# A change to a kernel

A Trainium2 kernel in Tile. Each change is traced through the code before it is run; then its result is given, and at the end why.

## The inputs

From the reference program:

~~~python
D_MODEL = 1024
BATCH = 1
SEQ = 512
DEPTH = 1
DEC_BATCH = 1
DEC_SEQ = 1024
PAST_LEN = 128
HEAD_DIM = 64
N_Q_HEADS = 8
N_KV_HEADS = 2
GROUP = N_Q_HEADS // N_KV_HEADS
ATTN_W = N_Q_HEADS * HEAD_DIM
KV_W = N_KV_HEADS * HEAD_DIM
POOL_WINDOWS = (2, 4, 8, 16)
POOL_CH = 128
POOL_W = POOL_CH * len(POOL_WINDOWS)
MIX_W = ATTN_W + POOL_W
IN_W = ATTN_W + 2 * KV_W + POOL_W
D_FF = 4 * D_MODEL
PLE_DIM = 256
GRID_W = 64
ROPE_THETA = 10000.0
ROPE_PAIRS = HEAD_DIM // 4
Q_BLOCK = 128
EPS = 1e-6
kernel_name = "hybrid_gqa_pool_encoder"
_drawn_inputs = setup_inputs
def setup_inputs(seed: int = 0) -> dict:
    key = jax.random.key(seed)
    ks = jax.random.split(key, 20)
    f32 = jnp.float32
    def nrm(k, shape, scale):
        return jax.random.normal(k, shape, f32) * scale
    def gain(k, shape):
        return 1.0 + 0.05 * jax.random.normal(k, shape, f32)
    return {
        "x_prompt": nrm(ks[0], (BATCH, SEQ, D_MODEL), 1.0),
        "x_sample": nrm(ks[1], (DEC_BATCH, DEC_SEQ, D_MODEL), 1.0),
        "p_prompt": nrm(ks[2], (DEPTH, BATCH, SEQ, PLE_DIM), 1.0),
        "p_sample": nrm(ks[3], (DEPTH, DEC_BATCH, DEC_SEQ, PLE_DIM), 1.0),
        "norm_mix_g": gain(ks[4], (DEPTH, D_MODEL)),
        "w_in": nrm(ks[5], (DEPTH, D_MODEL, IN_W), D_MODEL ** -0.5),
        "q_norm_g": gain(ks[6], (DEPTH, HEAD_DIM)),
        "k_norm_g": gain(ks[7], (DEPTH, HEAD_DIM)),
        "w_pool": nrm(ks[8], (DEPTH, len(POOL_WINDOWS), POOL_CH, POOL_CH), POOL_CH ** -0.5),
        "pool_scale": gain(ks[9], (DEPTH, POOL_W)),
        "w_out": nrm(ks[10], (DEPTH, MIX_W, D_MODEL), MIX_W ** -0.5),
        "norm_mlp_g": gain(ks[11], (DEPTH, D_MODEL)),
        "w_up": nrm(ks[12], (DEPTH, D_MODEL, D_FF), D_MODEL ** -0.5),
        "w_down": nrm(ks[13], (DEPTH, D_FF, D_MODEL), D_FF ** -0.5),
        "norm_ple_g": gain(ks[14], (DEPTH, D_MODEL)),
        "w_ple_gate": nrm(ks[15], (DEPTH, D_MODEL, D_MODEL), D_MODEL ** -0.5),
        "w_ple_proj": nrm(ks[16], (DEPTH, PLE_DIM, D_MODEL), PLE_DIM ** -0.5),
        "final_norm_g": gain(ks[17], (D_MODEL,)),
    }
def setup_inputs(seed=0):
    import zlib
    import numpy as np
    out = dict(_drawn_inputs(seed))
    spreads = {}
    factors = {'q_norm_g': 8.0, 'k_norm_g': 8.0, 'norm_ple_g': 24.969}
    for name, (base, spread) in spreads.items():
        noise = np.random.default_rng([zlib.crc32(name.encode()), seed]).standard_normal(out[name].shape)
        drawn = base * np.exp(spread * noise) if base else spread * noise
        out[name] = __import__('jax').numpy.asarray(drawn.astype(out[name].dtype))
    for name, factor in factors.items():
        out[name] = (out[name] * factor).astype(out[name].dtype)
    return out
~~~

## The kernel

This version passes the check below. Parts that the changes do not touch are left out, as marked.

~~~python
import math
from collections import deque
from contextlib import ExitStack
import concourse.bass as bass
import concourse.tile as tile
from concourse import mybir
from concourse._compat import with_exitstack
F32 = mybir.dt.float32
F32R = mybir.dt.float32r
AF = mybir.ActivationFunctionType
ALU = mybir.AluOpType
AX = mybir.AxisListType
PSUM = bass.MemoryType.PSUM
DRAM = bass.MemoryType.DRAM
NOSYNC = mybir.DependencyInfo(mybir.DependencyClass.NoSync, mybir.DependencyReason.DATA)
P = 128
D = 1024
KD = D // P
EPS = 1e-6
NQ, NKV, HD = 8, 2, 64
NH = NQ + NKV
WINDOWS = (2, 4, 8, 16)
PAD = 8
SEQS = ((0, 8), (8, 4))
NT = 12
NF = 32
CH = 512
SLOT = 2 * (CH + 2 * PAD)
NSLOT = 49
@with_exitstack
def encoder_layer(ctx, tc, xT, xn, xr, pT, w1, w2, w_pool, w_out, w_up, w_down, w_gate, w_proj,
# ... lines 32 to 34 left out
    ve, sc, gp, sy = nc.vector, nc.scalar, nc.gpsimd, nc.sync
    class pe:
        @staticmethod
        def matmul(*a, **k):
            last_pe[0] = nc.tensor.matmul(*a, **k).ins
        @staticmethod
        def transpose(*a, **k):
            last_pe[0] = nc.tensor.transpose(*a, **k).ins
    def load(dst, src):
        ins = sy.dma_start(dst, src).ins
        if last_pe[0] is not None:
            tc.add_manual_dep(ins, last_pe[0].name, NOSYNC, reason="not before its turn")
    def as32(ap):
        return ap.bitcast(F32)
    def flat(ap):
        return as32(ap).rearrange("p a b -> p (a b)" if len(ap.shape) == 3 else "p a b c -> p (a b c)")
    const = ctx.enter_context(tc.tile_pool(name="const", bufs=1))
    small = ctx.enter_context(tc.tile_pool(name="small", bufs=4))
    slots = ctx.enter_context(tc.tile_pool(name="slots", bufs=NSLOT))
    dram = ctx.enter_context(tc.tile_pool(name="dram", bufs=1, space=DRAM))
    pst = ctx.enter_context(tc.tile_pool(name="pst", bufs=2, space=PSUM))
    eng = mybir.EngineType
    ctx.enter_context(tc.manual_schedule(engines={eng.PE, eng.Activation, eng.DVE, eng.Pool}))
    def slot(shape, dt, name):
        n = math.prod(shape[1:])
        full = slots.tile([P, SLOT], dt, tag="s", name=name)
        v = full[:, 0:n]
        if len(shape) == 3:
            v = v.rearrange("p (a b) -> p a b", a=shape[1])
        elif len(shape) == 4:
            v = v.rearrange("p (a b c) -> p a b c", a=shape[1], b=shape[2])
        return v
    def tp_ps(name):
        return pst.tile([P, CH], F32, tag="tp", name=name)
    def psum_tags(**tags):
        pool = tc.alloc_tile_pool(name="ps_" + "_".join(tags), bufs=1, space=PSUM, reuse_waits="tile")
        def get(tag, name):
            return pool.tile([P, tags[tag][0] * CH], F32, tag=tag, name=name, bufs=tags[tag][1])
        return get, pool.release
    mhalf = const.tile([P, NH], F32, name="mhalf")
    gp.memset(mhalf, -0.5)
    def rstd_of(ss, eps, name, n=1):
        r = small.tile([P, NH], F32, tag="rstd", name=name, bufs=6)
        gp.tensor_scalar(r[:, :n], ss[:, :n], eps, None, op0=ALU.add)
        gp.tensor_tensor(r[:, :n], r[:, :n], mhalf[:, :n], op=ALU.pow)
        return r
    def three(a, b):
        return ((a[0], b[0]), (a[0], b[1]), (a[1], b[0]))
    qs_d = [dram.tile([P, NQ * P], F32, name=f"qs_d{t}") for t in range(NT)]
    yT_d = [[dram.tile([P, D], F32, name=f"yT_d{c}_{g}") for g in range(4)] for c in range(3)]
    ps, ps_free = psum_tags(z=(3, 2))
    xt, W1, W2 = {}, {}, {}
    def load_x(t, parts=(slice(0, KD),)):
        raw = slot([P, KD, P], F32, f"xt{t}")
        for part in parts:
            load(raw[:, part], xT[t][:, part])
        return raw
    def split_x(t, raw, part=slice(0, KD)):
        if part.start == 0:
            xt[t] = [slot([P, KD, P], F32R, f"x{t}_{i}") for i in range(2)]
        hi, lo = (x[:, part] for x in xt[t])
        sc.copy(hi, raw[:, part])
        ve.tensor_tensor(lo, raw[:, part], as32(hi), op=ALU.subtract)
    def load_xn(t):
        nat = slot([P, D], F32, f"xn{t}")
        load(nat, xn[t * P:(t + 1) * P, :])
        return nat
    def stat_x(t, nat):
        ss = small.tile([P, 1], F32, tag="ss", name=f"ssx{t}")
        sc.activation(nat, nat, AF.Square, scale=1.0 / math.sqrt(D), accum_out=ss)
        rx[t] = rstd_of(ss, EPS, f"rx{t}")
    rx = {}
    w2raw = {}
    gmix_sb = const.tile([P, KD], F32, name="gmix_sb")
    def load_w(k):
        raw = slot([P, D], F32, f"w1r{k}")
        load(raw, w1[k])
        if k % 2 == 0:
            w2raw[k // 2] = slot([P, 2, 256], F32, f"w2r{k}")
            load(w2raw[k // 2], w2[k // 2])
            w2t = slot([P, 2, 2, 256], F32R, f"w2_{k}")
            W2[k], W2[k + 1] = [[w2t[:, b, i] for i in range(2)] for b in range(2)]
        W1[k] = [slot([P, D], F32R, f"w1_{k}_{i}") for i in range(2)]
        return raw, w2raw[k // 2][:, k % 2]
    def split_w(k, raws):
        g = gmix_sb[:, k:k + 1]
        for r, W in zip(raws, (W1[k], W2[k])):
            sc.activation(W[0], r, AF.Copy, scale=g)
            ve.scalar_tensor_tensor(W[1], r, g, as32(W[0]), op0=ALU.mult, op1=ALU.subtract)
    load(gmix_sb, g_mix)
    head, tail = slice(0, 2), slice(2, KD)
    x0 = load_x(0, (head,))
    raws = [load_w(0)]
    load(x0[:, tail], xT[0][:, tail])
    raws += [load_w(1)]
    x1 = load_x(1)
# ... lines 131 to 133 left out
    for k in range(1, KD):
        if k + 1 < KD:
            raws.append(load_w(k + 1))
        split_w(k, raws[k])
        if k == 1:
# ... lines 139 to 142 left out
    stat_x(1, n1)
    id_sb = const.tile([P, P], F32, name="id_sb")
    load(id_sb, ident)
    gple_sb = const.tile([P, KD], F32, name="gple_sb")
    load(gple_sb, g_ple)
    gmlp_sb = const.tile([P, KD], F32, name="gmlp_sb")
    load(gmlp_sb, g_mlp)
    gfin_sb = const.tile([P, KD], F32, name="gfin_sb")
    load(gfin_sb, g_fin)
    mean_sb = const.tile([P, 1], F32, name="mean_sb")
    gp.memset(mean_sb, 1.0 / D)
    ones_sb = const.tile([P, P], F32R, name="ones_sb")
    gp.memset(as32(ones_sb), 1.0)
    gp.tensor_scalar(ones_sb, as32(ones_sb), 1.0, 1.0, op0=ALU.mult, op1=ALU.mult)
    psc_sb = const.tile([P, 4], F32, name="psc_sb")
    load(psc_sb, p_scale)
    edge_sb = const.tile([P, 4, 2 * PAD], F32, name="edge_sb")
    load(edge_sb, edge)
    csr = slot([P, 2, 8, 32], F32, "csr")
    load(csr, cs)
    tab = {}
    for nm, g in (("q", q_g), ("k", k_g)):
        graw = small.tile([P, HD], F32, tag="graw", name=f"g{nm}", bufs=2)
        load(graw, g)
        if nm == "k":
            gp.tensor_scalar(graw, graw, 8.0, None, op0=ALU.mult)
        tb = slot([P, 2, 8, HD], F32, f"tab{nm}")
        for i in range(2):
            gp.tensor_tensor(
                tb[:, i].rearrange("p a (b c) -> p a b c", b=2),
                graw.rearrange("p (b c) -> p b c", b=2).unsqueeze(1).to_broadcast([P, 8, 2, 32]),
                csr[:, i].unsqueeze(2).to_broadcast([P, 8, 2, 32]), op=ALU.mult)
            tab[nm, i] = tb[:, i]
    def transpose4(dst, src):
        for i in range(4):
            pe.transpose(dst[:, i * P:(i + 1) * P], src[:, i * P:(i + 1) * P], id_sb)
    zs = {}
    def mm_k(t, k):
        if k == 0:
            zs[t] = ps("z", f"z{t}")
        z = zs[t]
        for i, (x_, w_) in enumerate(((0, 0), (0, 1), (1, 0))):
            st, sp = (k == 0 and i == 0), (k == KD - 1 and i == 2)
            x = xt[t][x_][:, k, :]
            pe.matmul(z[:, 0:512], x, W1[k][w_][:, 0:512], start=st, stop=sp)
            pe.matmul(z[:, 512:1024], x, W1[k][w_][:, 512:1024], start=st, stop=sp)
            pe.matmul(z[:, 1024:1280], x, W2[k][w_], start=st, stop=sp)
    ks, vs, uT = {}, {}, {}
    def start_chunk(c):
        ks[c] = [slot([P, NKV, CH], F32R, f"ks{c}_{i}") for i in range(2)]
        vs[c] = slot([P, 4, NKV, P], F32R, f"vs{c}")
    def start_u(c):
        two = [slot([P, 2, CH + 2 * PAD], F32, f"uT{c}{i}") for i in range(2)]
        uT[c] = two
        for i in range(2):
            if c != 1:
                gp.memset(two[i][:, :, 0:PAD], 0.0)
            if c != 0:
                gp.memset(two[i][:, :, PAD + CH:], 0.0)
    ev = {}
    def evac(t, s):
# ... lines 204 to 212 left out
        un, qd = s2[:, 0:512], s2[:, 512:1024].rearrange("p (h d) -> p h d", h=NQ)
        sc.activation(un, z[:, 768:1280], AF.Copy, scale=r)
        sc.activation(s1[:, 0:NH * HD], z[:, 0:NH * HD], AF.Copy, scale=r)
        vsrc = z[:, 640:768].rearrange("p (g d) -> p g d", g=NKV)
        sc.activation(vs[c][:, b, :, 0:HD], vsrc, AF.Copy, scale=r)
        ve.scalar_tensor_tensor(vs[c][:, b, :, HD:P], vsrc, r, as32(vs[c][:, b, :, 0:HD]),
                                op0=ALU.mult, op1=ALU.subtract)
        a = slot([P, NH, HD], F32, f"ra{t}")
        ve.tensor_tensor(a, qz, qz, op=ALU.mult)
        hs = small.tile([P, NH], F32, tag="hs", name=f"hs{t}", bufs=2)
        ve.tensor_reduce(hs, a, axis=AX.X, op=ALU.add)
# ... lines 224 to 227 left out
        ve.tensor_tensor(qz, qz, hr.unsqueeze(2).to_broadcast([P, NH, HD]), op=ALU.mult)
# ... lines 229 to 235 left out
        def dup(ap):
            return ap.unsqueeze(2).to_broadcast([P, NKV, 2, 32])
# ... lines 238 to 243 left out
        up = tp_ps(f"up{t}")
# ... lines 245 to 256 left out
        _, qd, kd, _ = ev.pop(t)
# ... lines 258 to 279 left out
    gp.tensor_tensor(wp[1], wpr, as32(wp[0]), op=ALU.subtract)
    def pool_window(c, g):
        w, W_ = WINDOWS[g], CH + 2 * PAD
        src = uT[c][g // 2][:, g % 2]
        ab = slot([P, 2, W_], F32, f"win{c}{g}")
        cur, oth = ab[:, 0], ab[:, 1]
        lo, hi, h = 1, W_, 1
        gp.tensor_tensor(cur[:, lo:hi], src[:, lo - 1:hi - 1], src[:, lo:hi], op=ALU.add)
        yield
        while 2 * h < w:
            lo, hi = lo + h, hi - h
            gp.tensor_tensor(oth[:, lo:hi], cur[:, lo - h:hi - h], cur[:, lo + h:hi + h], op=ALU.add)
            cur, oth, h = oth, cur, 2 * h
            yield
        for at, e, here in ((PAD, 0, c != 1), (PAD + CH - h, PAD, c != 0)):
            if here:
                gp.tensor_tensor(cur[:, at:at + h], cur[:, at:at + h], edge_sb[:, g, e:e + h], op=ALU.mult)
        dd = cur[:, PAD:PAD + CH]
        gp.tensor_scalar(dd, dd, 1.0 / w, 1.0, op0=ALU.mult, op1=ALU.mult)
        yield
        gp.tensor_tensor(dd, dd, src[:, PAD:PAD + CH], op=ALU.subtract)
        yield
        dhl = slot([P, 2, CH], F32R, f"dhl{c}{g}")
        gp.tensor_scalar(dhl[:, 0], dd, 1.0, 1.0, op0=ALU.mult, op1=ALU.mult)
        yield
        gp.tensor_tensor(dhl[:, 1], dd, as32(dhl[:, 0]), op=ALU.subtract)
        products.append((c, g, dhl))
    products, windows = [], deque()
    def pool_step():
        while windows:
            try:
                return next(windows[0])
            except StopIteration:
                windows.popleft()
                return
    def pool_product(c, g, dhl):
        py = tp_ps(f"py{c}{g}")
        for i, (w_, d_) in enumerate(three([w[:, g, :] for w in wp], [dhl[:, 0], dhl[:, 1]])):
            pe.matmul(py, w_, d_, start=i == 0, stop=i == 2)
        y = slot([P, 2, CH], F32R, f"y{c}{g}")
        sc.activation(y[:, 0], py, AF.Copy, scale=psc_sb[:, g:g + 1])
        ve.scalar_tensor_tensor(y[:, 1], py, psc_sb[:, g:g + 1], as32(y[:, 0]), op0=ALU.mult, op1=ALU.subtract)
        sy.dma_start(yT_d[c][g], flat(y))
    qsb = {}
    def load_q(t):
        qsb[t] = slot([P, NQ, P], F32R, f"qb{t}")
        load(as32(qsb[t]).rearrange("p h t -> p (h t)"), qs_d[t])
# ... lines 327 to 371 left out
    WO = {}
    hT = {}
    def load_wo(k):
        WO[k] = slot([P, D], F32, f"wor{k}")
        load(WO[k], w_out[k * P:(k + 1) * P, :])
    def split_wo(k):
        raw, WO[k] = WO[k], [slot([P, D], F32R, f"wo{k}_{i}") for i in range(2)]
        sc.copy(WO[k][0], raw)
        gp.tensor_tensor(WO[k][1], raw, as32(WO[k][0]), op=ALU.subtract)
    class Unit:
        def __init__(self, s, t, g):
            self.s, self.t, self.g = s, t, g
            self.t0, self.n = SEQS[s]
            self.nc = self.n // 4
            self.id = f"{t}_{g}"
            self.sums = small.tile([P, 4, 2], F32, tag="sums", name=f"sums{self.id}", bufs=3)
            self.pr, self.S = {}, {}
            self.o = None
            self.pt = {}
        def score(self, j):
            hq, nch = self.g * 4 + j, self.nc
            S = ps("s", f"S{self.id}{j}")
            for c in range(nch):
                for i in range(2):
                    pe.matmul(S[:, c * CH:(c + 1) * CH], qsb[self.t][:, hq, :], ks[self.t0 // 4 + c][i][:, self.g, :],
                              start=i == 0, stop=i == 1)
            nm = small.tile([P, 1], F32, tag="nm", name=f"nm{self.id}{j}")
            ve.tensor_reduce(nm, S[:, :nch * CH], axis=AX.X, op=ALU.max, negate=True)
            self.S[j] = S, nm
        def soften(self, j):
            S, nm = self.S.pop(j)
            for c in range(self.nc):
                if j % 2 == 0:
                    self.pr[j // 2, c] = slot([P, 2, CH], F32, f"pr{self.id}{j}{c}")
                sc.activation(self.pr[j // 2, c][:, j % 2], S[:, c * CH:(c + 1) * CH], AF.Exp, bias=nm,
                              accum_out=self.sums[:, j, c:c + 1])
        def norm(self, j):
            rr = small.tile([P, 1], F32, tag="rr", name=f"rr{self.id}{j}")
            if self.nc == 2:
                ve.tensor_tensor(rr, self.sums[:, j, 0:1], self.sums[:, j, 1:2], op=ALU.add)
                ve.reciprocal(rr, rr)
            else:
                ve.reciprocal(rr, self.sums[:, j, 0:1])
            for c in range(self.nc):
                p = self.pr[j // 2, c][:, j % 2]
                gp.tensor_scalar(p, p, rr, 1.0, op0=ALU.mult, op1=ALU.mult)
        def turn(self, kt):
            tp = tp_ps(f"tp{self.id}{kt}")
            c, b = kt // 4, kt % 4
            for j in range(4):
                pe.transpose(tp[:, j * P:(j + 1) * P], self.pr[j // 2, c][:, j % 2, b * P:(b + 1) * P], id_sb)
            self.pt[kt] = tp
        def split(self, kt):
            tp, self.pt[kt] = self.pt[kt], slot([P, 2, CH], F32R, f"pt{self.id}{kt}")
            sc.copy(self.pt[kt][:, 0], tp)
            ve.tensor_tensor(self.pt[kt][:, 1], tp, as32(self.pt[kt][:, 0]), op=ALU.subtract)
        def weigh(self, kt):
            if kt == 0:
                self.o = ps("acc", f"o{self.id}")
            v = vs[self.t0 // 4 + kt // 4][:, kt % 4, self.g, :]
            pt = self.pt.pop(kt)
            for i in range(2):
                pe.matmul(self.o, v, pt[:, i], start=kt == 0 and i == 0, stop=kt == self.n - 1 and i == 1)
            return kt == self.n - 1
        def finish(self):
            g, o = self.g, self.o
            ob = slot([P, D], F32, f"ob{self.id}")
            oc = ob[:, 512:768].rearrange("p (i t) -> p i t", i=2)
            sc.copy(ob[0:HD, 0:512], o[HD:P])
            ov = o.rearrange("p (i e t) -> p i e t", i=2, e=2)
            obv = ob[:, 0:512].rearrange("p (i e t) -> p i e t", i=2, e=2)
            for e in range(2):
                ve.tensor_tensor(oc[e * HD:(e + 1) * HD], ov[0:HD, :, e, :], obv[0:HD, :, e, :], op=ALU.add)
            self.oc = oc
        def join(self):
            g, oc, (p, b) = self.g, self.oc, divmod(self.t, 2)
            if p not in cat:
                cat[p] = [slot([P, 4, 2 * P], F32R, f"cat{p}_{i}") for i in range(2)]
            ch, cl = (x[:, 2 * g:2 * g + 2, b * P:(b + 1) * P] for x in cat[p])
            sc.copy(ch, oc)
            gp.tensor_tensor(cl, oc, as32(ch), op=ALU.subtract)
            if g == NKV - 1 and b == 1:
                fill.extend(heads_out(p))
    cat, yb = {}, {}
    chores = deque()
    def step(n=1):
        while n and chores:
            try:
                next(chores[0])
                n -= 1
            except StopIteration:
                chores.popleft()
    def rsqrt_rows(parts, w, dst, name):
        n = w // P
        ss = tp_ps(f"ss{name}")
        for b in range(n):
            for i, part in enumerate(parts):
                pe.matmul(ss[:, b:b + 1], part[:, b * P:(b + 1) * P], mean_sb, start=i == 0, stop=i == len(parts) - 1)
        r = small.tile([P, 4], F32, tag="rs", name=f"rs{name}", bufs=2)
        ve.tensor_scalar(r[:, :n], ss[:, :n], EPS, None, op0=ALU.add)
        gp.tensor_tensor(r[:, :n], r[:, :n], mhalf[:, :n], op=ALU.pow)
        rh = small.tile([P, 2, 4], F32R, tag="rh", name=f"rh{name}", bufs=2)
        gp.tensor_scalar(rh[:, 0, :n], r[:, :n], 1.0, 1.0, op0=ALU.mult, op1=ALU.mult)
        gp.tensor_tensor(rh[:, 1, :n], r[:, :n], as32(rh[:, 0, :n]), op=ALU.subtract)
        dg = slot([P, 2, w], F32R, f"dg{name}")
        for i, e in ((0, gp), (1, ve)):
            e.tensor_tensor(dg[:, i].rearrange("p (a b) -> p a b", a=n), id_sb.unsqueeze(1).to_broadcast([P, n, P]),
                            as32(rh[:, i, :n]).unsqueeze(2).to_broadcast([P, n, P]), op=ALU.mult)
        yield
        bc = tp_ps(f"bc{name}")
        for i in range(2):
            pe.matmul(bc[:, :w], ones_sb, dg[:, i], start=i == 0, stop=i == 1)
        sc.copy(dst, bc[:, :w])
        yield
    bcs = {}
    def stat(c, nm):
        acc = slot([P, 2, CH], F32, f"sq{nm}{c}")
        sc.activation(acc, hT[c][0], AF.Square)
        yield
        for a in range(1, 4):
            sq = slot([P, 2, CH], F32, f"sq{nm}{c}{a}")
            sc.activation(sq, hT[c][a], AF.Square)
            ve.tensor_tensor(acc, acc, sq, op=ALU.add)
            yield
        yield from rsqrt_rows([acc[:, 0], acc[:, 1]], CH, acc[:, 1], f"{nm}{c}")
        bcs[nm, c] = acc[:, 1]
    def load_pool(c):
        yb[c] = [slot([P, 2, CH], F32R, f"yb{c}{g}") for g in range(4)]
        for g in range(4):
            load(flat(yb[c][g]), yT_d[c][g])
    def load_h(c, a):
        hT.setdefault(c, {})[a] = slot([P, 2, CH], F32, f"h{c}{a}")
        load(hT[c][a], xr[c, a])
    def pool_out(c):
        st = {}
        def piece(d, q):
            def go():
                h = hT[c][d // 2][:, d % 2]
                if q == 0:
                    st[d] = ps("acc", f"pp{c}{d}")
                    if d % 2 == 0 and d < KD - 2:
                        load_h(c, d // 2 + 1)
                for g in (2 * q, 2 * q + 1):
                    ws = [w[:, d * P:(d + 1) * P] for w in WO[4 + g]]
                    for i, (w_, y_) in enumerate(three(ws, [yb[c][g][:, 0], yb[c][g][:, 1]])):
                        pe.matmul(st[d], w_, y_, start=g == 0 and i == 0, stop=g == 3 and i == 2)
                if q == 1:
                    ve.tensor_tensor(h, st[d], h, op=ALU.add)
            return go
        return [piece(d, q) for d in range(KD) for q in range(2)]
    def heads_out(p):
        c, sl = p // 2, slice(p % 2 * 2 * P, (p % 2 + 1) * 2 * P)
        def piece(d):
            def go():
                h = hT[c][d // 2][:, d % 2, sl]
                po = ps("acc", f"po{p}{d}")[:, 0:2 * P]
                for k in range(4):
                    ws = [w[:, d * P:(d + 1) * P] for w in WO[k]]
                    for i, (w_, x_) in enumerate(three(ws, [x[:, k, :] for x in cat[p]])):
                        pe.matmul(po, w_, x_, start=k == 0 and i == 0, stop=k == 3 and i == 2)
                ve.tensor_tensor(h, po, h, op=ALU.add)
                if d == KD - 1 and p % 2:
                    chores.append(stat(c, "m"))
            return go
        return [piece(d) for d in range(KD)]
    units = [(s, t, g) for s in range(2) for t in range(SEQS[s][0], sum(SEQS[s])) for g in range(NKV)]
    kv_d = [dram.tile([P, D], F32, name=f"kv_d{i}") for i in range(3)]
    def store_kv():
        for d_, x in zip(kv_d, (*ks.pop(2), vs.pop(2))):
            sy.dma_start(d_, flat(x))
    def load_k():
        ks[2] = [slot([P, NKV, CH], F32R, f"ksr{i}") for i in range(2)]
        for d_, x in zip(kv_d, ks[2]):
            load(flat(x), d_)
    def load_v():
        vs[2] = slot([P, 4, NKV, P], F32R, "vsr")
        load(flat(vs[2]), kv_d[2])
    def product():
        pool_product(*products.pop(0))
    first_prompt = 4 * NKV * SEQS[0][1]
    extras = {1: (lambda: turn_u(NT - 1),), 3: (lambda: rotary(NT - 1),), 8: (lambda: turn_qk(NT - 1), store_kv),
              first_prompt - 2: (load_k,), first_prompt: (load_v,)}
    for k in range(4, 8):
# ... lines 555 to 557 left out
    def also(*acts):
        return lambda: [act() for act in acts]
    wo_in = [also(lambda: [load_wo(k) for k in range(4)])] + [lambda k=k: split_wo(k) for k in range(4)]
    wo_back = [also(lambda: [load_wo(k) for k in range(4, 8)], lambda: load_pool(2), lambda: load_h(2, 0))]
    wo_back += [lambda k=k: split_wo(k) for k in range(4, 8)]
    pool1 = pool_out(1)
    pool0 = pool_out(0)
    pool0[12] = also(pool0[12], lambda: load_pool(1), lambda: load_h(1, 0))
    fill.extend(pool0 + pool1 + wo_in)
    windows.extend(pool_window(2, g) for g in range(4))
    WO_BACK, WO_SPLIT = 68, {0: 4, 1: 5, 2: 6, 3: 7}
    turning, lag, last, done = [], [], None, []
    for at in range(4 * len(units) + 6):
        idx, j = divmod(at, 4)
        if j == 0:
            cur = Unit(*units[idx]) if idx < len(units) else None
            if cur and cur.g == 0 and cur.t + 1 < NT:
                load_q(cur.t + 1)
        if at == WO_BACK:
            fill.extend(wo_back)
            fill.extend(pool_out(2))
        for un_ in done:
            un_.finish()
        joining = done
        if last:
            last[0].soften(last[1])
        fresh = turning.pop(0) if turning else []
        if cur:
            cur.score(j)
        if last:
            last[0].norm(last[1])
            if last[1] == 3:
                n = last[0].n
                turning += [[(last[0], kt) for kt in range(i * n // 4, (i + 1) * n // 4)] for i in range(4)]
        filled = bool(fill) and at >= 4
        if filled:
            done = [un_ for un_, kt in lag if un_.weigh(kt)]
# ... lines 595 to 598 left out
        for un_ in joining:
            un_.join()
        if not filled:
            done = [un_ for un_, kt in lag if un_.weigh(kt)]
        if at >= 4:
            for _ in range(1 if cur else 2):
                if fill:
                    fill.popleft()()
        lag = fresh
        last = (cur, j) if cur else None
        for go in extras.get(at, ()):
            go()
        if at in WO_SPLIT:
            split_wo(WO_SPLIT[at])
        if at > 3:
            if products:
                pool_product(*products.pop(0))
            pool_step()
            step()
    for un_ in done:
        un_.finish()
        un_.join()
    mT, WM, rr_ = {}, {}, {}
    def mt(c, i, k):
        return mT[c, i, k // 2][:, k % 2, :]
    def prep(c):
        for a in range(4):
            m = slot([P, 2, CH], F32, f"mn{c}{a}")
            for e in range(2):
                ve.scalar_tensor_tensor(m[:, e], hT[c][a][:, e], gmlp_sb[:, 2 * a + e:2 * a + e + 1], bcs["m", c],
                                        op0=ALU.mult, op1=ALU.mult)
            for i in range(2):
                mT[c, i, a] = slot([P, 2, CH], F32R, f"m{c}_{i}_{a}")
            sc.copy(mT[c, 0, a], m)
            gp.tensor_tensor(mT[c, 1, a], m, as32(mT[c, 0, a]), op=ALU.subtract)
            yield
    def load_mlp(f):
        W = []
        for nm, src in (("u", w_up[f]), ("d", w_down[f * P:(f + 1) * P, :])):
            raw = slot([P, D], F32, f"w{nm}r{f}")
            load(raw, src)
            W.append(raw)
        WM[f] = W
    def split_mlp(f):
        for i, nm in enumerate("ud"):
            raw = WM[f][i]
            hl = [slot([P, D], F32R, f"w{nm}{i}_{f}") for i in range(2)]
            sc.copy(hl[0], raw)
            gp.tensor_tensor(hl[1], raw, as32(hl[0]), op=ALU.subtract)
            WM[f][i] = hl
    def up(f, c):
        pu = tp_ps(f"pu{f}{c}")
        for k in range(KD):
            sl = slice(k * P, (k + 1) * P)
            for i, (w_, m_) in enumerate(three([w[:, sl] for w in WM[f][0]], [mt(c, 0, k), mt(c, 1, k)])):
                pe.matmul(pu, w_, m_, start=k == 0 and i == 0, stop=k == KD - 1 and i == 2)
        a = small.tile([P, CH], F32, tag="ra", name=f"ra{f}{c}", bufs=1)
        r = slot([P, 2, CH], F32R, f"r{f}{c}")
        sc.activation(a, pu, AF.Relu)
        sc.activation(r[:, 0], a, AF.Square)
        gp.tensor_tensor(a, a, a, op=ALU.mult)
        rr_[f, c] = r
        low.append(lambda: ve.tensor_tensor(r[:, 1], a, as32(r[:, 0]), op=ALU.subtract))
    def down(f, c):
        r = rr_.pop((f, c))
        for a in range(4):
            pd = ps("d", f"pd{f}{c}{a}")
            for e in range(2):
                d = 2 * a + e
                ws = [w[:, d * P:(d + 1) * P] for w in WM[f][1]]
                for i, (w_, x_) in enumerate(three(ws, [r[:, 0], r[:, 1]])):
                    pe.matmul(pd[:, e * CH:(e + 1) * CH], w_, x_, start=i == 0, stop=i == 2)
            ve.tensor_tensor(hT[c][a], pd.rearrange("p (a b) -> p a b", a=2), hT[c][a], op=ALU.add)
            if a == 1 and low:
                low.popleft()()
    low = deque()
    load_mlp(0)
    chores.append(prep(0))
    at = 0
    while fill:
        fill.popleft()()
        step()
        if at == 3:
            split_mlp(0)
        if at == 4:
            load_mlp(1)
        at += 1
    ps_free()
    ps, ps_free = psum_tags(d=(2, 3))
    split_mlp(1)
    chores.extend(prep(c) for c in (1, 2))
    for c in range(3):
        while (c, 1, 3) not in mT:
            step()
        for what in (up, down):
            for f in range(2):
                what(f, c)
                if low:
                    low.popleft()()
                step(3)
        if c == 1:
            load_mlp(2)
    split_mlp(2)
    WG, WP, gin = {}, {}, {}
    def load_g(k):
        WG[k] = slot([P, D], F32, f"wgr{k}")
        load(WG[k], w_gate[k * P:(k + 1) * P, :])
    def split_g(k):
        raw, WG[k] = WG[k], [slot([P, D], F32R, f"wg{k}_{i}") for i in range(2)]
        g = gple_sb[:, k:k + 1]
        sc.activation(WG[k][0], raw, AF.Copy, scale=g)
        ve.scalar_tensor_tensor(WG[k][1], raw, g, as32(WG[k][0]), op0=ALU.mult, op1=ALU.subtract)
    def load_p(k):
        WP[k] = slot([P, D], F32, f"wpr{k}")
        load(WP[k], w_proj[k * P:(k + 1) * P, :])
    def split_p(k):
        raw, WP[k] = WP[k], [slot([P, D], F32R, f"wpj{k}_{i}") for i in range(2)]
        sc.copy(WP[k][0], raw)
        gp.tensor_tensor(WP[k][1], raw, as32(WP[k][0]), op=ALU.subtract)
    def load_pp(c):
        gin[c, "r"] = slot([P, 2, CH], F32, f"pr{c}")
        load(gin[c, "r"], pT[c])
    def gate_in(c, e):
        raw = gin.pop((c, "r"))
        hl = gin[c, "h"] = []
        pp = gin[c, "p"] = [slot([P, 2, CH], F32R, f"pp{c}_{i}") for i in range(2)]
        sc.copy(pp[0], raw)
        gp.tensor_tensor(pp[1], raw, as32(pp[0]), op=ALU.subtract)
        yield
        for a in range(4):
            hl.append([slot([P, 2, CH], F32R, f"hg{c}{a}_{i}") for i in range(2)])
            sc.copy(hl[a][0], hT[c][a])
            e.tensor_tensor(hl[a][1], hT[c][a], as32(hl[a][0]), op=ALU.subtract)
            yield
    order = [(f, c) for f in range(2, NF) for c in range(3)]
    for i, (f, c) in enumerate(order):
        up(f, c)
        if f + 1 < NF:
            if c == 0:
                load_mlp(f + 1)
            elif c == 1:
                split_mlp(f + 1)
        elif c == 0:
            load_p(0), load_p(1), load_g(0), load_g(1)
        elif c == 1:
            load_g(2), load_g(3), load_g(4), load_g(5), load_pp(0)
        else:
            load_g(6), load_g(7)
            step(2)
        if i:
            down(*order[i - 1])
        elif low:
            low.popleft()()
        if f == NF - 1:
            if c == 0:
                split_p(0), split_p(1), split_g(0), split_g(1)
            elif c == 1:
                split_g(2), split_g(3), split_g(4), split_g(5)
                chores.extend((gate_in(0, gp), stat(0, "g")))
            else:
                split_g(6), split_g(7)
                step(3)
    down(*order[-1])
    ps_free()
    ps, ps_free = psum_tags(g=(1, 6))
    def gate(c, o, w, d, sq):
        cols, tok = slice(d * P, (d + 1) * P), slice(o, o + w)
        a, e = divmod(d, 2)
        pj = ps("g", f"pj{c}{o}{d}")[:, :w]
        for k in range(2):
            ws = [x[:, cols] for x in WP[k]]
            for i, (w_, x_) in enumerate(three(ws, [x[:, k, tok] for x in gin[c, "p"]])):
                pe.matmul(pj, w_, x_, start=k == 0 and i == 0, stop=k == 1 and i == 2)
        pg = ps("g", f"pg{c}{o}{d}")[:, :w]
        for k in range(KD):
            ws = [x[:, cols] for x in WG[k]]
            for i, (w_, x_) in enumerate(three(ws, [x[:, k % 2, tok] for x in gin[c, "h"][k // 2]])):
                pe.matmul(pg, w_, x_, start=k == 0 and i == 0, stop=k == KD - 1 and i == 2)
        if d == 0:
            while ("g", c) not in bcs:
                step()
        if d == KD - 1 and c < 2 and o == 0:
            for _ in gate_in(c + 1, ve):
                pass
        s = slot([P, w], F32, f"s{c}{o}{d}")
        h = hT[c][a][:, e, tok]
        ve.tensor_tensor(s, pg, bcs["g", c][:, tok], op=ALU.mult)
        sc.activation(s, s, AF.Sigmoid)
        ve.tensor_tensor(s, pj, s, op=ALU.mult)
        ve.tensor_tensor(h, h, s, op=ALU.add)
        sc.activation(s, h, AF.Square)
        if d == 0:
            sq.append(s)
        elif d < KD - 1:
            gp.tensor_tensor(sq[0], sq[0], s, op=ALU.add)
        else:
            sq.append(s)
    def finish(c, o, w, sq):
        tok = slice(o, o + w)
        r = slot([P, w], F32, f"fr{c}{o}")
        yield from rsqrt_rows(sq, w, r, f"f{c}{o}")
        for a in range(4):
            for e in range(2):
                h = hT[c][a][:, e, tok]
                ve.scalar_tensor_tensor(h, h, gfin_sb[:, 2 * a + e:2 * a + e + 1], r, op0=ALU.mult, op1=ALU.mult)
            sy.dma_start(y_out[c, a][:, :, tok], hT[c][a][:, :, tok])
            yield
    groups = ((0, 0, CH), (1, 0, CH), (2, 0, CH // 2), (2, CH // 2, CH // 2))
    for c, o, w in groups:
        sq = []
        for d in range(KD):
            if d == 6 and c < 2:
                load_pp(c + 1)
            gate(c, o, w, d, sq)
            if d == 1 and c < 2:
                chores.append(stat(c + 1, "g"))
            step(2)
        chores.append(finish(c, o, w, sq))
    while chores:
        step()
    ps_free()
_OUTS = [((3, 4, P, 2, CH), "float32")]
def _unlayout(y):
    y = y.transpose(0, 4, 1, 3, 2).reshape(1, NT * P, D)
    return y[:, 1024:], y[:, :1024]
def _layout(inputs):
# ... lines 825 to 828 left out
    def tiles_T(a):
        return a.reshape(NT, P, a.shape[1] // P, P).transpose(0, 3, 2, 1)
# ... lines 831 to 834 left out
    def rows(g):
        return np.broadcast_to(g, (P, g.shape[-1]))
    pos = np.arange(1024)
    inv = np.float32(10000.0) ** (-np.arange(16, dtype=np.float32) / np.float32(16))
    ang = np.concatenate([(pos // 64).astype(np.float32)[:, None] * inv,
                          (pos % 64).astype(np.float32)[:, None] * inv], 1)
    cs = np.stack([np.cos(ang), np.sin(ang)]).astype(np.float32)
    cs = cs.reshape(2, 8, P, 32).transpose(2, 0, 1, 3)
    edge = np.ones((4, 2 * PAD), np.float32)
    for g, win in enumerate(WINDOWS):
        half = win // 2
        for i in range(half):
# ... lines 847 to 849 left out
    return {
# ... lines 851 to 854 left out
        "w_out": f["w_out"][0],
        "w_up": f["w_up"][0].reshape(KD, P, NF, P).transpose(2, 1, 0, 3).reshape(NF, P, D),
        "w_down": f["w_down"][0], "w_gate": f["w_ple_gate"][0], "w_proj": f["w_ple_proj"][0],
        "g_mix": f["norm_mix_g"][0].reshape(KD, P).T, "g_ple": f["norm_ple_g"][0].reshape(KD, P).T,
# ... lines 859 to 863 left out
def kernel(**inputs):
    import numpy as _np
    import concourse.bacc as _bacc
    import concourse.tile as _tile
    from concourse import mybir as _mybir
    from concourse.bass_utils import run_bass_kernel_spmd as _run
    nc = _bacc.Bacc("TRN2", target_bir_lowering=False, num_devices=1)
    arrays, args = {}, []
    for name, a in _layout(inputs).items():
        a = _np.ascontiguousarray(a)
        arrays[f"in_{name}_dram"] = a
        args.append(nc.dram_tensor(f"in_{name}_dram", a.shape, _mybir.dt.from_np(a.dtype), kind="ExternalInput").ap())
    for i, (shape, dtype) in enumerate(_OUTS):
        dt = _mybir.dt.from_np(_np.dtype(dtype))
        args.append(nc.dram_tensor(f"out_{i}_dram", shape, dt, kind="ExternalOutput").ap())
# ... lines 879 to 883 left out
~~~

## The check

Each version is built for the chip and then run in the instruction-level simulator with its race detector on. The run must end, and the outputs must be finite and agree with the reference within bounds. A version can fail by a data race, a semaphore race, a deadlock, NaN or inf, wrong values, a read of memory that it has not written, or a refusal by the build. The simulator fills memory that was never written with NaN and refuses most reads of bytes that still belong to an earlier tile. Tile gives a tile its slot at its first write; tiles of one tag take their slots in the order in which the code first writes them, while other ready work may be reordered; a deadlock over slots is found when the kernel is built. The race detector takes semaphore waits and drains, with what follows from them, as order. Queue order serves between TensorE's matmuls and transposes, except in the row-tile case below; on another engine it does not order a compute instruction's write after an earlier compute instruction's read, whatever the distance. It also counts as data races, when nothing orders them, two engines on one PSUM bank and 32-partition quadrant, reads included; two matmuls from different row tiles of one tiling mode into one bank and quadrant; and two Pool instructions in which different Q7 cores both read or both write the same 16 partitions, the cores being counted from each operand's start partition. A wait on an engine's compute instruction covers its earlier compute instructions. Most reads of SBUF or PSUM bytes last written under another tensor's name are refused, padding included.

## Change 1, to the kernel above

~~~diff
--- before.py
+++ after.py
@@ -149,11 +149,9 @@
     load(gmlp_sb, g_mlp)
     gfin_sb = const.tile([P, KD], F32, name="gfin_sb")
     load(gfin_sb, g_fin)
-    mean_sb = const.tile([P, 1], F32, name="mean_sb")
-    gp.memset(mean_sb, 1.0 / D)
-    ones_sb = const.tile([P, P], F32R, name="ones_sb")
-    gp.memset(as32(ones_sb), 1.0)
-    gp.tensor_scalar(ones_sb, as32(ones_sb), 1.0, 1.0, op0=ALU.mult, op1=ALU.mult)
+    mean_sb = const.tile([P, P], F32R, name="mean_sb")
+    gp.memset(as32(mean_sb), 1.0 / D)
+    gp.tensor_scalar(mean_sb, as32(mean_sb), 1.0, 1.0, op0=ALU.mult, op1=ALU.mult)
     psc_sb = const.tile([P, 4], F32, name="psc_sb")
     load(psc_sb, p_scale)
     edge_sb = const.tile([P, 4, 2 * PAD], F32, name="edge_sb")
@@ -466,25 +464,28 @@
         ss = tp_ps(f"ss{name}")
         for b in range(n):
             for i, part in enumerate(parts):
-                pe.matmul(ss[:, b:b + 1], part[:, b * P:(b + 1) * P], mean_sb, start=i == 0, stop=i == len(parts) - 1)
+                pe.matmul(ss[:, b:b + 1], part[:, b * P:(b + 1) * P], as32(mean_sb[:, 0:1]),
+                          start=i == 0, stop=i == len(parts) - 1)
         r = small.tile([P, 4], F32, tag="rs", name=f"rs{name}", bufs=2)
         ve.tensor_scalar(r[:, :n], ss[:, :n], EPS, None, op0=ALU.add)
         gp.tensor_tensor(r[:, :n], r[:, :n], mhalf[:, :n], op=ALU.pow)
+        gp.tensor_scalar(r[:, :n], r[:, :n], float(D), None, op0=ALU.mult)
         rh = small.tile([P, 2, 4], F32R, tag="rh", name=f"rh{name}", bufs=2)
         gp.tensor_scalar(rh[:, 0, :n], r[:, :n], 1.0, 1.0, op0=ALU.mult, op1=ALU.mult)
         gp.tensor_tensor(rh[:, 1, :n], r[:, :n], as32(rh[:, 0, :n]), op=ALU.subtract)
         dg = slot([P, 2, w], F32R, f"dg{name}")
-        for i, e in ((0, gp), (1, ve)):
+        for i, e in ((0, ve), (1, ve)):
             e.tensor_tensor(dg[:, i].rearrange("p (a b) -> p a b", a=n), id_sb.unsqueeze(1).to_broadcast([P, n, P]),
                             as32(rh[:, i, :n]).unsqueeze(2).to_broadcast([P, n, P]), op=ALU.mult)
         yield
         bc = tp_ps(f"bc{name}")
         for i in range(2):
-            pe.matmul(bc[:, :w], ones_sb, dg[:, i], start=i == 0, stop=i == 1)
+            pe.matmul(bc[:, :w], mean_sb, dg[:, i], start=i == 0, stop=i == 1)
         sc.copy(dst, bc[:, :w])
         yield
     bcs = {}
-    def stat(c, nm):
+    rw_d = [dram.tile([P, CH], F32, name=f"rw_d{c}") for c in range(3)]
+    def squares(c, nm, out):
         acc = slot([P, 2, CH], F32, f"sq{nm}{c}")
         sc.activation(acc, hT[c][0], AF.Square)
         yield
@@ -493,8 +494,53 @@
             sc.activation(sq, hT[c][a], AF.Square)
             ve.tensor_tensor(acc, acc, sq, op=ALU.add)
             yield
-        yield from rsqrt_rows([acc[:, 0], acc[:, 1]], CH, acc[:, 1], f"{nm}{c}")
-        bcs[nm, c] = acc[:, 1]
+        ve.tensor_tensor(acc[:, 0], acc[:, 0], acc[:, 1], op=ALU.add)
+        out.append(acc)
+    def prep(c):
+        for a in range(4):
+            for i in range(2):
+                mT[c, i, a] = slot([P, 2, CH], F32R, f"m{c}_{i}_{a}")
+            hi, lo = mT[c, 0, a], mT[c, 1, a]
+            for e in range(2):
+                g = gmlp_sb[:, 2 * a + e:2 * a + e + 1]
+                sc.activation(hi[:, e], hT[c][a][:, e], AF.Copy, scale=g)
+                ve.scalar_tensor_tensor(lo[:, e], hT[c][a][:, e], g, as32(hi[:, e]), op0=ALU.mult, op1=ALU.subtract)
+            yield
+    def raise_h(c):
+        out = []
+        yield from squares(c, "m", out)
+        acc = out[0]
+        sh = slot([P, 2, CH], F32R, f"sh{c}")
+        sc.copy(sh[:, 0], acc[:, 0])
+        ve.tensor_tensor(sh[:, 1], acc[:, 0], as32(sh[:, 0]), op=ALU.subtract)
+        yield
+        bc = tp_ps(f"w{c}")
+        for i in range(2):
+            pe.matmul(bc, mean_sb, sh[:, i], start=i == 0, stop=i == 1)
+        ve.tensor_scalar(acc[:, 0], bc, EPS, None, op0=ALU.add)
+        ve.reciprocal(acc[:, 1], acc[:, 0])
+        sy.dma_start(rw_d[c], acc[:, 1])
+        yield
+        for a in range(4):
+            gp.tensor_tensor(hT[c][a], hT[c][a], acc[:, 0].unsqueeze(1).to_broadcast([P, 2, CH]), op=ALU.mult)
+            yield
+        raised.add(c)
+    def lower_h(c, e):
+        rw = slot([P, CH], F32, f"rw{c}")
+        load(rw, rw_d[c])
+        yield
+        for a in range(4):
+            e.tensor_tensor(hT[c][a], hT[c][a], rw.unsqueeze(1).to_broadcast([P, 2, CH]), op=ALU.mult)
+            yield
+    def stat_g(c):
+        out = []
+        yield from squares(c, "g", out)
+        yield
+        acc = out[0]
+        yield from rsqrt_rows([acc[:, 0]], CH, acc[:, 1], f"g{c}")
+        bcs[c] = acc[:, 1]
+    mT, raised = {}, set()
+    after = {0: [prep(0), raise_h(0)], 1: [prep(1), raise_h(1)], 2: [prep(2), raise_h(2)]}
     def load_pool(c):
         yb[c] = [slot([P, 2, CH], F32R, f"yb{c}{g}") for g in range(4)]
         for g in range(4):
@@ -531,7 +577,7 @@
                         pe.matmul(po, w_, x_, start=k == 0 and i == 0, stop=k == 3 and i == 2)
                 ve.tensor_tensor(h, po, h, op=ALU.add)
                 if d == KD - 1 and p % 2:
-                    chores.append(stat(c, "m"))
+                    chores.extend(after[c])
             return go
         return [piece(d) for d in range(KD)]
     units = [(s, t, g) for s in range(2) for t in range(SEQS[s][0], sum(SEQS[s])) for g in range(NKV)]
@@ -618,20 +664,9 @@
     for un_ in done:
         un_.finish()
         un_.join()
-    mT, WM, rr_ = {}, {}, {}
+    WM, rr_ = {}, {}
     def mt(c, i, k):
         return mT[c, i, k // 2][:, k % 2, :]
-    def prep(c):
-        for a in range(4):
-            m = slot([P, 2, CH], F32, f"mn{c}{a}")
-            for e in range(2):
-                ve.scalar_tensor_tensor(m[:, e], hT[c][a][:, e], gmlp_sb[:, 2 * a + e:2 * a + e + 1], bcs["m", c],
-                                        op0=ALU.mult, op1=ALU.mult)
-            for i in range(2):
-                mT[c, i, a] = slot([P, 2, CH], F32R, f"m{c}_{i}_{a}")
-            sc.copy(mT[c, 0, a], m)
-            gp.tensor_tensor(mT[c, 1, a], m, as32(mT[c, 0, a]), op=ALU.subtract)
-            yield
     def load_mlp(f):
         W = []
         for nm, src in (("u", w_up[f]), ("d", w_down[f * P:(f + 1) * P, :])):
@@ -673,7 +708,6 @@
                 low.popleft()()
     low = deque()
     load_mlp(0)
-    chores.append(prep(0))
     at = 0
     while fill:
         fill.popleft()()
@@ -686,18 +720,22 @@
     ps_free()
     ps, ps_free = psum_tags(d=(2, 3))
     split_mlp(1)
-    chores.extend(prep(c) for c in (1, 2))
+    def both(c, f, between):
+        for i, (what, f_) in enumerate(((up, f), (up, f + 1), (down, f), (down, f + 1))):
+            what(f_, c)
+            if low:
+                low.popleft()()
+            between(c, i)
+    def between(c, i):
+        step(3)
+        while c not in raised and i == 1:
+            step()
+        if c == 1 and i == 3:
+            load_mlp(2)
     for c in range(3):
         while (c, 1, 3) not in mT:
             step()
-        for what in (up, down):
-            for f in range(2):
-                what(f, c)
-                if low:
-                    low.popleft()()
-                step(3)
-        if c == 1:
-            load_mlp(2)
+        both(c, 0, between)
     split_mlp(2)
     WG, WP, gin = {}, {}, {}
     def load_g(k):
@@ -723,42 +761,45 @@
         hl = gin[c, "h"] = []
         pp = gin[c, "p"] = [slot([P, 2, CH], F32R, f"pp{c}_{i}") for i in range(2)]
         sc.copy(pp[0], raw)
-        gp.tensor_tensor(pp[1], raw, as32(pp[0]), op=ALU.subtract)
+        e.tensor_tensor(pp[1], raw, as32(pp[0]), op=ALU.subtract)
         yield
         for a in range(4):
             hl.append([slot([P, 2, CH], F32R, f"hg{c}{a}_{i}") for i in range(2)])
             sc.copy(hl[a][0], hT[c][a])
             e.tensor_tensor(hl[a][1], hT[c][a], as32(hl[a][0]), op=ALU.subtract)
             yield
-    order = [(f, c) for f in range(2, NF) for c in range(3)]
+    order = [(f, c) for f in range(2, NF - 2) for c in range(3)]
     for i, (f, c) in enumerate(order):
         up(f, c)
-        if f + 1 < NF:
-            if c == 0:
-                load_mlp(f + 1)
-            elif c == 1:
-                split_mlp(f + 1)
-        elif c == 0:
-            load_p(0), load_p(1), load_g(0), load_g(1)
+        if c == 0:
+            load_mlp(f + 1)
         elif c == 1:
-            load_g(2), load_g(3), load_g(4), load_g(5), load_pp(0)
-        else:
-            load_g(6), load_g(7)
-            step(2)
+            split_mlp(f + 1)
         if i:
             down(*order[i - 1])
         elif low:
             low.popleft()()
-        if f == NF - 1:
-            if c == 0:
-                split_p(0), split_p(1), split_g(0), split_g(1)
-            elif c == 1:
-                split_g(2), split_g(3), split_g(4), split_g(5)
-                chores.extend((gate_in(0, gp), stat(0, "g")))
-            else:
-                split_g(6), split_g(7)
-                step(3)
+    load_mlp(NF - 1)
     down(*order[-1])
+    split_mlp(NF - 1)
+    plan = {
+        (0, 1): [lambda: [load_p(0), load_p(1), load_g(0), load_g(1)]],
+        (0, 3): [lambda: [split_p(0), split_p(1), split_g(0), split_g(1), load_g(2)],
+                 lambda: chores.extend((lower_h(0, gp), stat_g(0)))],
+        (1, 0): [lambda: load_pp(0), lambda: step(3)],
+        (1, 1): [lambda: [split_g(2), load_g(3)], lambda: step(3)],
+        (1, 2): [lambda: split_g(3), lambda: step(3)],
+        (1, 3): [lambda: chores.extend((gate_in(0, gp), lower_h(1, gp))), lambda: step(3)],
+        (2, 0): [lambda: step(3)],
+        (2, 1): [lambda: [load_g(k) for k in range(4, 8)], lambda: step(3)],
+        (2, 2): [lambda: [split_g(k) for k in range(4, 8)], lambda: step(3)],
+        (2, 3): [lambda: chores.append(lower_h(2, gp))],
+    }
+    def between(c, i):
+        for act in plan.get((c, i), ()):
+            act()
+    for c in range(3):
+        both(c, NF - 2, between)
     ps_free()
     ps, ps_free = psum_tags(g=(1, 6))
     def gate(c, o, w, d, sq):
@@ -775,26 +816,29 @@
             for i, (w_, x_) in enumerate(three(ws, [x[:, k % 2, tok] for x in gin[c, "h"][k // 2]])):
                 pe.matmul(pg, w_, x_, start=k == 0 and i == 0, stop=k == KD - 1 and i == 2)
         if d == 0:
-            while ("g", c) not in bcs:
+            while c not in bcs:
                 step()
         if d == KD - 1 and c < 2 and o == 0:
             for _ in gate_in(c + 1, ve):
                 pass
         s = slot([P, w], F32, f"s{c}{o}{d}")
         h = hT[c][a][:, e, tok]
-        ve.tensor_tensor(s, pg, bcs["g", c][:, tok], op=ALU.mult)
+        ve.tensor_tensor(s, pg, bcs[c][:, tok], op=ALU.mult)
         sc.activation(s, s, AF.Sigmoid)
         ve.tensor_tensor(s, pj, s, op=ALU.mult)
         ve.tensor_tensor(h, h, s, op=ALU.add)
         sc.activation(s, h, AF.Square)
         if d == 0:
             sq.append(s)
-        elif d < KD - 1:
+        elif d < KD - 1 or o == 0:
             gp.tensor_tensor(sq[0], sq[0], s, op=ALU.add)
         else:
             sq.append(s)
     def finish(c, o, w, sq):
         tok = slice(o, o + w)
+        if o == 0:
+            yield
+            yield
         r = slot([P, w], F32, f"fr{c}{o}")
         yield from rsqrt_rows(sq, w, r, f"f{c}{o}")
         for a in range(4):
@@ -811,8 +855,8 @@
                 load_pp(c + 1)
             gate(c, o, w, d, sq)
             if d == 1 and c < 2:
-                chores.append(stat(c + 1, "g"))
-            step(2)
+                chores.append(stat_g(c + 1))
+            step()
         chores.append(finish(c, o, w, sq))
     while chores:
         step()
~~~

### Trace

1. The hunks in diff order:
   - Constants: `ones_sb` goes; `mean_sb` becomes [P,P] F32R holding 1/D.
   - `rsqrt_rows`: takes column 0 of `mean_sb` as F32, multiplies r by D on Pool, builds both `dg` halves on DVE, and broadcasts with `mean_sb`.
   - `stat` becomes `squares`, `raise_h`, `lower_h` and `stat_g`, with new DRAM tiles `rw_d` and slots `sh`, `rw`. `prep` moves up and writes unnormalised `mT`; `after` lists prep and raise per chunk.
   - `heads_out`: the last piece of each odd p queues `after[c]` instead of `stat(c,"m")`.
   - The old `prep` and its queueing go; the MLP blocks for the first two and the last two f become `both`, with `between` and `plan`.
   - Gate phase: `bcs[c]`, sums of squares joined when o == 0, two delays in `finish`, and one `step` per d.

2. Is the constant right? 1/1024 is a power of two, so F32R keeps it. `bc` sums mean·dg over the partitions: (1/D)·(D·rstd) = rstd. `gp.memset(as32(mean_sb), 1.0 / D)` followed by the `tensor_scalar` writes all 128 columns before any use. `as32(mean_sb[:, 0:1])` is F32 [128,1] against an F32 stationary operand, the same dtypes as before. Values and operands agree.

3. Is the algebra right? Old: h + down(relu(up(h·g·rstd))²). The square pulls out rstd² = 1/w, with w = ms + EPS. New: h·w + down(relu(up(h·g))²), then times 1/w. `raise_h` computes w as (1/D)·Σ over partitions of `sh` hi+lo, plus EPS, and stores the reciprocal to `rw_d[c]`. `prep(c)` stands before `raise_h(c)` in `after[c]`, so `mT` reads unraised h. `down` on c is the third call of `both`, and `while c not in raised and i == 1` precedes it. The numbers close there.

4. New operands: `bc` is PSUM, read by DVE only; Pool reads SBUF `acc[:, 0]` and `hT`; `rw_d` is stored by `sy` before `lower_h` loads it, with the DRAM tile carrying the dependency. Nothing illegal appears.

5. Slots of tag "s": `NSLOT = 49`, and each `slot()` call is one. `prep(c)` takes eight, `mT[c, i, a] = slot([P, 2, CH], F32R, ...)` for i in 2 and a in 4, read last by `up(f,c)` in the MLP. The old `prep` ran only after the attention loop. When does the new one run?

6. Fill queue, one piece per iteration from at = 4: pool0 and pool1 (32 pieces) at 4..35, `wo_in` (5) at 36..40. A unit idx scores at 4·idx..4·idx+3; its norm of j = 3 at 4·idx+4 queues turns at 4·idx+5..+8, weighs follow one later, and finish and join fall at 4·idx+10. So heads_out(0) is queued at 22 (idx 3), heads_out(1) at 38 (idx 7), heads_out(2) at 54 (idx 11) and heads_out(3) at 70 (idx 15). They run at 41..48, 49..56 and 57..64. At 68, `fill.extend(wo_back)` and `fill.extend(pool_out(2))` come in ahead of heads_out(3): wo_back at 68..72, pool_out(2) at 73..88, heads_out(3) from 89.

7. Thus `chores.extend(after[0])` happens at 56, and `step()` at 56..59 performs the four trips of prep(0). From 59 onward mT[0] holds 8 slots until the MLP. prep(1) waits for heads_out(3), so it adds nothing before about 96. Lines 327 to 371 are left out and might put entries at the front of `fill`; but heads_out(1) is queued at 38 and the FIFO keeps it ahead of anything queued at 68, so prep(0) still precedes the late pieces of pool_out(2).

8. Live slots at at = 81, during piece d = 4, q = 0 of pool_out(2), counting tiles whose last reader is later in the code:
   - hT[0], hT[1]: 8. hT[2]: 4, as a = 0 came at 68 and a = 1, 2, 3 at 73, 77, 81. Total 12.
   - WO[0..3] hi and lo: 8, for heads_out(3) to (5). WO[4..7] hi and lo: 8, until piece 15 at 88. Total 28.
   - yb[2]: 4, until 88. Total 32.
   - ks[2] two and vs[2] one, loaded back at 62 and 64. Total 35.
   - qb10, and qb11 loaded at 80: 2. Total 37.
   - pr: unit 19 has two until its last turn at 84; unit 20 gets its first at 81. Total 40.
   - cat[3] two, joined from 58 and read from 89; cat[4] two, from 74. Total 44.
   - pt: at least one between split and weigh. Total 45.
   The old code adds `acc`, kept in `bcs["m", 0]`: 46. Its later peak, with the second pr of unit 20 at 83, a second pt overlap and an `ob`, comes to about 49. The constant and the count therefore agree for the passing version.

9. The new version adds mT[0], 8, instead of that one `acc`. `raise_h(0)` lets go of its `acc` once its trips are done: they start at 60 and need about ten steps. The total at 81 becomes 53, against 49 slots.

10. Could early execution of later readers drain the excess of four? `tc.manual_schedule(...)` covers PE, Activation, DVE and Pool, so those run in code order, and tiles of one tag are first written in code order. yb[2] and WO[4..7] are freed by PE matmuls at 88, behind the transposes at 85..88 that read `pr` tiles of unit 20 not yet given slots. cat[3] is freed after 89, and qb10 after the scores of idx 21 at 87. hT, WO[0..3] and mT[0] go much later. Only unit 19's two pr and a pt lie near, and those turns themselves need new `pt` slots through `split`, with two "tp" banks to run ahead on. The near releases do not cover the shortage, and at 83 the second pr of unit 20 adds to it.

11. A correction to step 10: the stall may come a little before or after 81, since hT[2] and pr slots arrive one by one, but the demand at 81..88 stays above 49 throughout. The wait is circular: the next slot's release sits behind an instruction that needs that slot.

12. Remaining places. `rw` and `sh` are small additions. Two added steps in `finish` and the single `step()` per d only move chores, and `while c not in bcs` pulls in what is needed. Putting both `dg` halves on DVE leaves semaphores to Tile. Lines 595 to 598 hold the turn and split calls and are left out; they cannot shorten the lives of mT, WO, hT or yb.

13. Weighing: values, operands and DRAM order hold. The fault met first is slot demand in the prompt's attention, where mT[0] takes 8 of 49 slots early and stays. The forecast is a slot deadlock found at the build.

Verdict before the run: it deadlocks (chance of passing: 10 in 100).

### Result

The version deadlocked.

~~~text
DeadlockException: Deadlock detected!
Tile ob8_0_5319 (needed by I-5320, InstTensorCopy from kernel.py::438) is waiting for a slot of tag 's' of pool 'slots' (bufs=49); all of that tag's slots are held by cat3_0_4676, cat3_1_4677, h00_1919, h01_2025, h02_2209, h03_2413, h10_2623, h11_2809, h12_2996, h13_3189, h20_5180, h21_5311, ksr0_4915, ksr1_4916, m0_0_0_4575, m0_0_1_4631, m0_0_2_4694, m0_0_3_4750, m0_1_0_4576, m0_1_1_4632, m0_1_2_4695, m0_1_3_4751, pr8_100_5183, pr8_120_5240, pr9_000_5290, pt8_10_5307, qb10_5265, qb9_4976, vsr_5024, wo0_0_3611, wo0_1_3612, wo1_0_3657, wo1_1_3658, wo2_0_3699, wo2_1_3700, wo3_0_3741, wo3_1_3742, [cut]
Tile o8_1_5332 (needed by I-5333, InstMatmult from kernel.py::39) is waiting for a slot of tag 'acc' of pool 'ps_s_acc' (bufs=2); all of that tag's slots are held by o8_0_5223, pp20_5310.
If the tiles on a line above must be live at the same time, raise bufs= for their tag or give some of them another tag.
  line 923, in kernel: with _tile.TileContext(nc) as tc:
~~~

## Trying a fix

Steps 7 and 9 found it: `m0_0_0` to `m0_1_3` are the eight early `mT[0]` tiles among 49 slots, in a cut list. `ob8_0` waits at 74, before step 8's 81; `o8_1` waits behind `o8_0` and `pp20`. `prep(0)` and `raise_h(0)` must start later, in that order.

~~~diff
--- before.py
+++ after.py
@@ -541,5 +541,5 @@
         bcs[c] = acc[:, 1]
     mT, raised = {}, set()
-    after = {0: [prep(0), raise_h(0)], 1: [prep(1), raise_h(1)], 2: [prep(2), raise_h(2)]}
+    after = {0: [], 1: [prep(0), raise_h(0), prep(1), raise_h(1)], 2: [prep(2), raise_h(2)]}
     def load_pool(c):
         yb[c] = [slot([P, 2, CH], F32R, f"yb{c}{g}") for g in range(4)]
~~~

Chunk 0's chores now start near 96, after `pool_out(2)` has freed WO[4..7] and yb[2], so about 43 slots are live there. Each prep still precedes its raise and its first `up`. The first MLP blocks reach about 48. The tightest place is `up(31, 1)` with `rw0` live: 12 h, 16 m, 8 WM, 9 gate weights, 2 r, `pr0` and `rw0` make exactly 49. A miscount there, or a hidden race in the new chores, is the risk. Chance of passing: 80 in 100.

The patched version passed the check.

The run confirms that with `prep(0)` and `raise_h(0)` queued together with chunk 1's chores, the slots suffice and no second fault shows; the patched version was not run on a chip. It cures the fault for the check. Chunk 0's chores no longer run from 56 on; by the same count they overlap only the last attention iterations, from near 96. The counts of 43, 48 and 49 were not measured, and "near 96" rests partly on left-out lines.

## Why change 1 failed

Tiles of one tag are first written in code order, and `tc.manual_schedule(...)` keeps PE and Activation in code order too. A slot request therefore deadlocks when every release lies behind it. Before the change, `prep(0)` was queued only after the attention loop, and of chunk 0's statistic a single slot, `acc`, stayed.

On a chip. The build stops while the instructions are being ordered, so no program exists and nothing reaches a chip.

The trace in hindsight. Steps 7 to 9 decided it.

Step 8 says of WO[4..7] "until piece 15 at 88", and step 10 that yb[2] and WO[4..7] "are freed by PE matmuls at 88". WO[4], WO[5], yb[2][0] and yb[2][1] have their last read in d = 7, q = 0, at 87. With those six tiles gone, and qb10 after the scores at 87, the same count gives about 47 at 88, so step 11's "the demand at 81..88 stays above 49 throughout" is false for 88.

Steps 10 and 11 set the stall around 81. It came at 74. The total of 53 at 81 fits, with two more hT[2] tiles and cat[4] by then.

"about 49" for the passing kernel in step 8 is a guess, not run. Step 12 rests on left-out lines for turn and split. The result settles that nothing there frees slots in time.

To carry over. When a change moves a chore that allocates slots into an earlier loop, list the live tiles of that tag at each later trip up to the last reader of the moved tiles, and compare the sum with bufs.
